# A change to a kernel

A Trainium2 kernel in raw Bass. Each change is traced through the code before it is run; then its result is given, and at the end why.

## The inputs

From the reference program:

~~~python
D_MODEL = 2048
BATCH = 1
SEQ = 256
DEPTH = 1
DEC_BATCH = 8
DEC_SEQ = 8
PAST_LEN = 1024
PAGE_SIZE = 128
ATT_HEADS = 8
HEAD_DIM = 128
ATT_W = ATT_HEADS * HEAD_DIM
SSM_W = D_MODEL - ATT_W
SSM_GROUP = 16
SSM_GROUPS = SSM_W // SSM_GROUP
SSM_STATE = 64
D_FF = 5632
CONV_W = 3
Q_BLOCK = 128
N_MOD = 6
IN_COLS = 3 * ATT_W + SSM_W + 2 * D_MODEL
DN_ALPHA = (2.0 * DEPTH) ** 0.25
DN_BETA = (8.0 * DEPTH) ** -0.25
LN_EPS = 1e-5
SB_BIAS_LO = -7.0
SB_BIAS_HI = -5.0
kernel_name = 'stick_breaking_s5_hybrid_step'
~~~

The reference program's inputs, by name, type and shape:

~~~text
x_prompt: float32 [1, 256, 2048]
x_sample: float32 [8, 8, 2048]
cache_k: float32 [1, 80, 128, 8, 128]
cache_v: float32 [1, 80, 128, 8, 128]
state_ssm_re: float32 [1, 8, 64, 64]
state_ssm_im: float32 [1, 8, 64, 64]
state_conv: float32 [1, 8, 2, 11264]
page_table: int32 [8, 8]
c_prompt: float32 [1, 2048]
c_sample: float32 [8, 2048]
w_ada: float32 [1, 2048, 12288]
b_ada: float32 [1, 12288]
w_in: float32 [1, 2048, 8192]
w_att_br: float32 [1, 1024, 2048]
w_ssm_br: float32 [1, 1024, 2048]
w_out: float32 [1, 2048, 2048]
sb_bias: float32 [1, 8]
ssm_a_re: float32 [1, 64, 64]
ssm_a_im: float32 [1, 64, 64]
ssm_log_dt: float32 [1, 64]
ssm_b_re: float32 [1, 64, 64, 16]
ssm_b_im: float32 [1, 64, 64, 16]
ssm_c_re: float32 [1, 64, 16, 64]
ssm_c_im: float32 [1, 64, 16, 64]
ssm_d: float32 [1, 1024]
w_glu: float32 [1, 1024, 1024]
b_glu: float32 [1, 1024]
ln1_g: float32 [1, 2048]
ln1_b: float32 [1, 2048]
w_up: float32 [1, 2048, 11264]
conv_w: float32 [1, 3, 11264]
conv_b: float32 [1, 11264]
w_down: float32 [1, 5632, 2048]
ln2_g: float32 [1, 2048]
ln2_b: float32 [1, 2048]
~~~

## The kernel

This version passes the check below. Parts that the changes do not touch are left out, as marked.

~~~python
import math
import concourse.bass as bass
from concourse import mybir
P = 128
F32 = mybir.dt.float32
F32R = mybir.dt.float32r
I32 = mybir.dt.int32
ALU = mybir.AluOpType
ACT = mybir.ActivationFunctionType
ds = bass.ds
D = 2048
NP = 256
SB, ST = 8, 8
T = NP + SB * ST
HEADS, HD = 8, 128
AW = HEADS * HD
SW = D - AW
GROUPS, GC, GS = 64, 16, 64
FF = 5632
PAGE, PAGES = 128, 8
KD = D // P
KA = AW // P
JF = FF // P
MODS = 6
NC = 1 + SB
CHUNK = 8
CP = NP // CHUNK
CT = CP + SB
GB = P // GC
# ... lines 30 to 32 left out
SCALE = HD ** -0.5
EXT = 2 + NP + SB * (2 + ST)
QUARTERS = [12, 12, 10, 10]
TWO_PI = (6.28125, 0.0019350051879882812, 2.0 * math.pi - 6.28125 - 0.0019350051879882812)
ROUND = 1.5 * 2.0 ** 23
PI_IN = 3.1415925
# ... lines 39 to 49 stand in the diff
    def mark(self, instruction):
        instruction.then_inc(self.sem, 1)
        if self.index is None:
            self.count += 1
# ... lines 54 to 60 stand in the diff
        self.settle()
def hybrid_step(nc, x_prompt, x_sample, cache_k, cache_v, state_ssm_re, state_ssm_im, state_conv, page_table,
                c_prompt, c_sample, w_ada, b_ada, w_in, w_att_br, w_ssm_br, w_out, sb_bias,
# ... lines 64 to 67 left out
    n_phys = cache_k.shape[1]
    S = {}
    def sem(name):
        S[name] = nc.alloc_semaphore(name)
        return S[name]
    base = (nc.sbuf_base + 127) // 128 * 128
    def at(name, shape, offset, dtype=F32):
        return nc.alloc_sbuf_tensor_at(name, shape, dtype, offset=base + offset)
    CH = T * 4
    small, r_x, r_h = 0, 16384, 16384 + KD * CH
    r_ring = r_h + 2 * KD * CH
    r_split = r_ring + RING * KD * P * 4
    r_u = r_split + 4 * KD * P * 4
    r_q, r_k, r_v = r_u + KA * CH, r_u + 2 * KA * CH, r_u + 3 * KA * CH
    r_vtok = r_v + KA * CH
    r_attl = r_vtok + 3 * AW * 4
    r_tail = r_attl + KA * CH
# ... lines 85 to 87 left out
    ident = at("ident", [P, P], small + 5568)
    mean_of = at("mean_of", [P, P], small + 6080)
    later = at("later", [P, P], small + 6592)
    ones = at("ones", [P, P], small + 7104)
    r_small2 = small + 7616
    masks = at("masks", [P, 384], small + 13312)
    lam8 = at("lam8", [P, 3, GROUPS], small + 14848)
    bias_h = at("bias_h", [P, HEADS], small + 15616)
    sign = at("sign", [P, 2], small + 15648)
    pages = at("pages", [1, SB * PAGES], small + 15680, I32)
    mask_new = at("mask_new", [ST, HEADS * ST], small + 15936)
# ... lines 99 to 103 left out
    projT = at("projT", [P, 4 * KA, T], r_u)
# ... lines 105 to 120 left out
    pows = [at(f"pow{n}", [P, GROUPS, CHUNK + 1], r_u + i * 2304) for i, n in enumerate(("R", "I"))]
    revs = [at(f"rev{n}", [P, GROUPS, CHUNK], r_u + 4608 + i * 2048) for i, n in enumerate(("R", "I"))]
    b1, b2, c1, c2 = (at(n, [P, GROUPS, GC], r_split + i * 4096) for i, n in enumerate(("b1", "b2", "c1", "c2")))
    bb1, bb2, bt = (at(n, [P, GROUPS, GC], r_split + (4 + i) * 4096) for i, n in enumerate(("bb1", "bb2", "bt")))
    V, VT, PT, PX, P_, w1s = (at(n, [P, GB, P], r_u + 8704 + i * 4096)
                              for i, n in enumerate(("V", "VT", "PT", "PX", "Pm", "w1s")))
    o_s = at("o_s", [P, P], r_u + 8704 + 6 * 4096)
# ... lines 128 to 134 stand in the diff
    pz, pe_, pS = (at(n, [P, 384], r_split + 25600 + i * 1536) for i, n in enumerate(("pz", "pe_", "pS")))
    kh = at("kh", [P, NP], r_split + 30208)
    vh = at("vh", [P, 2, HD], r_split + 31232)
    knew = at("knew", [P, HEADS, ST], r_split + 32256)
    bias_q = at("bias_q", [P, HQ], r_split + 32512)
    vnew = at("vnew", [ST, AW], r_small2)
    attH, attL = at("attH", [P, KA, T], r_v, F32R), at("attL", [P, KA, T], r_attl, F32R)
# ... lines 142 to 184 left out
    bank = [nc.alloc_psum_tensor(f"bank{i}", [P, 512], F32) for i in range(8)]
# ... lines 186 to 190 left out
    for name in ("c_landed x_landed params_landed ssm_landed pages_landed silu_ready ident_ready consts_ready "
                 "flipped flips_read ada_free ada_done act_ada prep_act prep_dve v_ready w_flipped w_read "
                 "w1_stored taps_stored p_stored zeros_stored p_ready mod_ready h_ready hi_done split_done chunk_done own_act "
                 "own_dve own_pool ytk_turned proj_ready u_stored v_stored k_stored vtok_read "
                 "head_staged pz_done state_step bias_landed carried w_saved y_saved p_exp_in p_ln p_s p_cs p_arg p_w p_pv att_p knew_staged vnew_landed "
                 "k_flipped kt_dve kt_act scored s_z s_e_in s_ln s_s s_r s_cs s_arg s_w s_pv att_s zn_done "
                 "uraw_landed w1_landed ug_ready w2_ready ug_flipped u_ready g_done g_read h0_landed scanned "
# ... lines 198 to 208 stand in the diff
    FFN = OUT + KD
    stages = [("proj", PROJ, KA, [KD] * 4), ("glu", GLU, KA // 4, [KA] * 4), ("merge", MERGE, KD, [KD, KA, KD, KA]),
              ("out", OUT, KD // 4, [KD] * 4)]
    n0, j0 = FFN, 0
    for q, nj in enumerate(QUARTERS):
        stages.append((f"up{q}", n0, nj // 2, [KD] * 4))
        stages.append((f"down{q}", n0 + 2 * nj, KD // 4, [nj] * 4))
# ... lines 216 to 220 left out
    w_in_d = w_in[0].rearrange("(k p) c -> p k c", p=P)
# ... lines 222 to 228 left out
    def alone(eng):
        eng.sem_inc(S["carried"], 1)
# ... lines 231 to 263 left out
        for first, dst in ((0, stage), (3 * KA, vtok), (2 * KA, stage)):
# ... lines 265 to 275 left out
        for first in (0, 4, 8):
# ... lines 277 to 279 left out
        for first in range(0, SB * 2, 4):
            yield ([(conv_raw[:, first + r, :], 2 * JF) for r in range(4)], P, conv_st[:, first:first + 4, :])
    def rows_out_turns():
        for first in range(0, NC * 2, 4):
# ... lines 284 to 295 left out
    with block:
        @block.sync
        def _(sp):
# ... lines 299 to 315 left out
            with sp.Fori(0, 8) as i:
                for cc in range(4):
                    ada_chunk(i * 4 + cc, cc)
            def load(n, s, K, src):
                sp.wait_ge(S["split_done"], n + 1)
                alone(sp)
# ... lines 322 to 353 stand in the diff
            sp.wait_ge(S["w1_stored"], 16 * BATCHES)
            sp.dma_start(h0raw[:, :, 0, :], state_ssm_re[0].rearrange("b g p -> g b p")).then_inc(S["h0_landed"], 16)
# ... lines 356 to 358 left out
            with sp.Fori(0, BATCHES) as i:
# ... lines 360 to 375 left out
            sp.dma_start(ytk[0:SB * ST, 2, :], y_tok[NP:T]).then_inc(S["ytk_landed"], 16)
            sp.wait_ge(S["y_pre"], KA)
# ... lines 378 to 391 left out
            for q, nj in enumerate(QUARTERS):
                n0 = first_of[f"up{q}"]
                with sp.Fori(0, nj // 2) as i:
                    for cc in range(4):
                        column = (j0 + cc // 2) * P + (cc % 2) * FF
# ... lines 397 to 403 left out
            for o, r in ((conv_prompt[0], 0), (conv_sample[0], 2)):
                n = o.shape[0] * 2
                sp.dma_start(o.rearrange("b i (r c) -> r (b i) c", c=P), rows_t[:, r:r + n, :]).then_inc(S["rows_stored"], 16)
            sp.wait_ge(S["flips_read"], 72)
            sp.dma_start(y_prompt[0].rearrange("(t p) d -> p t d", p=P), ytok[:, 0:2, :]).then_inc(S["y_out"], 16)
            sp.dma_start(y_sample.rearrange("b t d -> (b t) d"), ytok[0:SB * ST, 2, :]).then_inc(S["y_out"], 16)
            sp.wait_ge(S["rows_stored"], 32)
            sp.wait_ge(S["y_out"], 32)
        @block.gpsimd
        def _(pool):
            g = nc.gpsimd
            for name in ("w_saved", "y_saved"):
                pool.sem_inc(S[name], 1)
# ... lines 417 to 440 left out
            with pool.Fori(0, BATCHES) as i:
# ... lines 442 to 459 left out
                pool.sem_inc(S["w_saved"], 1)
                own.end(BATCHES)
            f = 4 + 8 + KD
            def store_rows(prompt, sample, src, name):
                pool.dma_start(prompt.rearrange("(t p) c -> p t c", p=P), src[:, 0:2, :]).then_inc(S[name], 16)
                pool.dma_start(sample, src[0:SB * ST, 2, :]).then_inc(S[name], 16)
# ... lines 466 to 468 left out
            store_rows(v_prompt[0, 0].rearrange("t h d -> t (h d)"), v_sample[0].rearrange("b t h d -> (b t) (h d)"), vtok, "v_stored")
            pool.wait_ge(S["flips_read"], f + 18)
            store_rows(k_prompt[0, 0].rearrange("t h d -> t (h d)"), k_sample[0].rearrange("b t h d -> (b t) (h d)"), stage, "k_stored")
            pool.wait_ge(S["chunk_done"], 2 + GLU)
            own.mark(g.memset(sR[:], 0.0))
            own.mark(g.memset(sz[:], 0.0))
            own.mark(g.memset(se[:], 0.0))
            own.step(g.memset(sS[:], 0.0))
# ... lines 477 to 500 stand in the diff
                pool.wait_ge(S["ug_flipped"], i + 1)
                alone(pool)
                for gg in range(GB):
                    last = g.tensor_copy(Ug[:, gg, :].rearrange("c (s n) -> c s n", n=GC), Uraw[:, :, gg * GC:(gg + 1) * GC])
                last.then_inc(S["ug_ready"], 1)
            pool.wait_ge(S["scanned"], 1)
            y_chunks = y_tok.rearrange("(c s) d -> c s d", s=CHUNK)
            with pool.Fori(0, BATCHES) as i:
# ... lines 509 to 517 left out
                pool.sem_inc(S["y_saved"], 1)
# ... lines 519 to 553 left out
        def _(pe):
            t = nc.tensor
            turned = [0]
            def turn(turns, ready=None):
                for n, (sources, rows, _) in enumerate(turns):
# ... lines 559 to 563 left out
                    for src, w in sources:
                        k = src.shape[0]
                        last = t.transpose(b[0:rows, c:c + w], src, ident[0:k, 0:k])
                        c += w
                    last.then_inc(S["flipped"], 1)
# ... lines 569 to 575 stand in the diff
            turn(setup_turns(), {0: lambda: pe.wait_ge(S["silu_ready"], 1), 1: lambda: pe.wait_ge(S["params_landed"], 9 * 16),
                                 3: lambda: pe.wait_ge(S["ssm_landed"], 11 * 16), 12: lambda: pe.wait_ge(S["x_landed"], 32)})
            def ada_chunk(m, landed, cc):
                pe.wait_ge(S["act_ada"], m + 1)
                b = bank[2 + cc % 2]
                for half in range(2):
                    s = (2 * cc + half) % ADA_RING
                    pe.wait_ge(ada_landed[s], landed)
                    for k in range(KD // 2):
                        last = t.matmul(b[:, 0:NC], ada_ring[s][:, k, :], cT[:, half * 8 + k, :],
                                        start=(half == 0 and k == 0), stop=(half == 1 and k == KD // 2 - 1))
                    last.then_inc(S["ada_free"], 1)
            with pe.Fori(0, 8) as i:
# ... lines 589 to 594 left out
                for gg in range(GB):
                    last = t.matmul(bank[6][:, gg * GC:(gg + 1) * GC], V[:, gg, :],
                                    c1[:, ds(i * GB + gg, 1), :].rearrange("p o n -> p (o n)"), start=True, stop=True)
                last.then_inc(S["w_flipped"], 1)
            def product(n, cc, K, half_n, high, low):
# ... lines 600 to 603 left out
                for k in range(K):
                    t.matmul(acc, a[:, k, :], high[:, k, :], start=(k == 0), stop=False)
                    t.matmul(acc, a[:, k, :], low[:, k, :], start=False, stop=False)
                    last = t.matmul(acc, b[:, k, :], high[:, k, :], start=False, stop=(k == K - 1))
                last.then_inc(S["chunk_done"], 1)
# ... lines 609 to 611 left out
            with pe.Fori(0, KA) as i:
# ... lines 613 to 617 left out
            for a_ in acc_free:
                pe.wait_ge(a_, GLU // 2 + 1)
# ... lines 620 to 632 stand in the diff
                    pe.wait_ge(S["kt_act"], i * PAGES + (p + 2))
                    if p == 0:
                        pe.wait_ge(S["s_e_in"], i + 1)
                    for h in range(HEADS):
                        a = p * HQ + h * ST
# ... lines 638 to 684 stand in the diff
                alone(pe)
                for gg in range(GB):
                    last = t.transpose(bank[4][:, gg * CT:(gg + 1) * CT], Ug[:, gg, :], ident[0:CT, 0:CT])
                last.then_inc(S["ug_flipped"], 1)
# ... lines 689 to 691 left out
                for b, w in ((5, W1), (6, W2)):
                    for gg in range(GB):
                        last = t.matmul(bank[b][:, gg * CT:(gg + 1) * CT], w[:, gg, :],
                                        U[:, ds(i * GB + gg, 1), :].rearrange("p o c -> p (o c)"), start=True, stop=True)
                last.then_inc(S["g_done"], 1)
# ... lines 697 to 702 left out
            with pe.Fori(0, BATCHES) as i:
# ... lines 704 to 707 left out
                for gg in range(GB):
                    o = bank[4 + gg // 4][0:CT, (gg % 4) * P:(gg % 4 + 1) * P]
                    t.matmul(o.rearrange("c (s n) -> c s n", n=GC), Us[:, gg, :], Kt[:, :, gg * GC:(gg + 1) * GC], start=True, stop=False)
                    last = t.matmul(o, Hs[:, gg, :], Pt[:, gg, :], start=False, stop=True)
                last.then_inc(S["y_done"], 1)
            pe.wait_ge(S["y_read"], BATCHES + 1)
            pe.wait_ge(S["ytk_landed"], 32)
            for c in range(KA):
                if c >= 4:
                    pe.wait_ge(S["y_pre"], c - 3)
                for tt in range(3):
                    rows = min(P, T - tt * P)
                    last = t.transpose(bank[4 + c % 4][:, tt * P:tt * P + rows], ytk[0:rows, tt, c * P:(c + 1) * P], ident[0:rows, 0:rows])
                last.then_inc(S["ytk_turned"], 1)
            pe.wait_ge(S["y_ready"], KA)
            passes(pe, "glu", None, 0, lambda i, _: [products(i, GLU, cc, KA, ygH, ygL) for cc in range(4)])
            pe.wait_ge(S["s_ready"], KA)
# ... lines 725 to 728 left out
            def layer_norm(nth):
# ... lines 730 to 732 left out
                last.then_inc(S["mean_done"], 1)
# ... lines 734 to 736 left out
                last.then_inc(S["var_done"], 1)
# ... lines 738 to 755 left out
        def _(act):
# ... lines 757 to 760 left out
            act.sem_inc(S["kt_act"], 1)
            act.sem_inc(S["y_read"], 1)
            for s in acc_free:
                act.sem_inc(s, 1)
            act.dma_start(xrows[:, 0:2, :], x_prompt[0].rearrange("(t p) d -> p t d", p=P)).then_inc(S["x_landed"], 16)
            act.dma_start(xrows[0:SB * ST, 2, :], x_sample.rearrange("b t d -> (b t) d")).then_inc(S["x_landed"], 16)
# ... lines 767 to 774 left out
            act.dma_start(log_dt[:], ssm_log_dt.to_broadcast([P, GROUPS])).then_inc(S["ssm_landed"], 16)
            act.dma_start(bias_h[:], sb_bias.to_broadcast([P, HEADS])).then_inc(S["bias_landed"], 16)
            act.wait_ge(S["angle_ready"], 1)
            a.activation(small64[:, 6, :], small64[:, 4, :], ACT.Sin).then_inc(S["prep_act"], 1)
            a.activation(small64[:, 7, :], small64[:, 4, :], ACT.Sin, scale=0.5).then_inc(S["prep_act"], 1)
            def ada_out(m, cc, credit=2):
                act.wait_ge(S["ada_free"], m * 2 + (ADA_RING + 2))
                a.activation(mod[:, ds(m, 1), :].rearrange("p o c -> p (o c)"), bank[2 + cc % 2][:, 0:NC], ACT.Identity,
                             bias=par[:, ds(m, 1)]).then_inc(S["act_ada"], 1)
# ... lines 784 to 811 left out
            def proj_pass(i, next_ks):
                for cc in range(4):
                    for e in range(2):
                        c2_ = 2 * cc + e
                        if e == 0:
                            wait_product(i, PROJ, cc)
                            a.activation(projT[:, ds(i * 4 + cc, 1), :].rearrange("p o t -> p (o t)"),
                                         bank[cc % 2][:, 0:T], ACT.Copy).then_inc(acc_free[cc % 2], 1)
                            split_ahead(i, PROJ, cc, next_ks, [KD] * 4)
                        ada_out(i * 8 + (2 * KD + c2_), c2_)
            act.wait_ge(S["w1_stored"], 16 * BATCHES)
            act.wait_ge(S["taps_stored"], 16 * BATCHES)
            with act.Fori(0, KA - 1) as i:
# ... lines 825 to 853 stand in the diff
            with act.Fori(0, BATCHES) as i:
                act.wait_ge(S["y_done"], i + 2)
                act.wait_ge(S["y_saved"], i + 1)
                for half in range(2):
                    for g4 in range(4):
                        last = a.activation(Yt[:, :, half * 4 + g4, :],
                                            bank[4 + half][0:CT, g4 * P:(g4 + 1) * P].rearrange("c (s n) -> c s n", n=GC), ACT.Copy)
                last.then_inc(S["y_read"], 1)
# ... lines 862 to 867 left out
            def glu_pass(i, next_ks):
                for cc in range(4):
# ... lines 870 to 873 left out
                    a.activation(gate[cc % 2][:], bank[cc % 2][:, 0:T], ACT.Sigmoid,
                                 bias=par[:, P + 120 + m:P + 121 + m]).then_inc(acc_free[cc % 2], 1)
# ... lines 876 to 885 left out
            act.wait_ge(S["s_ready"], KA)
# ... lines 887 to 896 left out
            for q, nj in enumerate(QUARTERS):
                n0 = first_of[f"up{q}"]
                def up_pass(i, next_ks, n0=n0, conv=conv, q=q):
                    for cc in range(4):
# ... lines 901 to 903 left out
                        a.activation(ext[cc][:, 2:2 + NP], b[:, 0:NP], ACT.Copy).then_inc(S["conv_ev"], 1)
                        tail = ext[cc][:, NP + 2:EXT].rearrange("p (b t) -> p b t", b=SB)
                        a.activation(tail[:, :, 2:2 + ST], samples(b), ACT.Copy).then_inc(acc_free[cc % 2], 1)
# ... lines 907 to 917 left out
        def _(dve):
# ... lines 919 to 924 left out
            MUL, ADD, SUB = ALU.mult, ALU.add, ALU.subtract
# ... lines 926 to 965 left out
            v.tensor_scalar(ang, ang, PI_IN, -PI_IN, ALU.min, ALU.max).then_inc(S["angle_ready"], 1)
# ... lines 967 to 1015 left out
            v.tensor_tensor(bb2[:], bb2[:], bt[:], SUB).then_inc(S["prep_dve"], 1)
# ... lines 1017 to 1031 left out
            def modulate(k, shift, scale, high, low, ready, tmp):
# ... lines 1033 to 1036 left out
                v.tensor_tensor(low[:, k, :], tmp, high[:, k, :].bitcast(F32), SUB).then_inc(ready, 1)
# ... lines 1038 to 1056 left out
            def proj_pass(i, next_ks):
                for cc in range(4):
                    split_ahead(i, PROJ, cc, next_ks, [KD] * 4)
# ... lines 1060 to 1067 left out
            read_turns(turns[0:12])
            dve.wait_ge(S["u_stored"], 32)
# ... lines 1070 to 1122 stand in the diff
                own.mark(v.tensor_scalar(W2[:, :, 0:GS], W1[:, :, GS:P], -1.0, None, MUL))
                v.tensor_copy(W2[:, :, GS:P], W1[:, :, 0:GS]).then_inc(S["w2_ready"], 1)
                dve.wait_ge(S["g_done"], i + 2)
                own.mark(v.tensor_copy(G[:, 0, ds(i * GB, GB), :], bank[5][:, 0:GB * CT].rearrange("p (g c) -> p g c", g=GB)))
                v.tensor_copy(G[:, 1, ds(i * GB, GB), :], bank[6][:, 0:GB * CT].rearrange("p (g c) -> p g c", g=GB)).then_inc(S["g_read"], 1)
                own.end(BATCHES)
# ... lines 1129 to 1134 left out
            with dve.Fori(0, CP) as c:
# ... lines 1136 to 1138 left out
                for half in range(2):
                    own.mark(v.tensor_tensor(t1[:, half, :], state(0, half), l_re, MUL))
                    ins = v.tensor_tensor(t2[:, half, :], state(0, 1 - half), l_neg if half else l_im, MUL)
# ... lines 1142 to 1156 left out
            for c in range(KA):
# ... lines 1158 to 1162 left out
                if c >= 1:
                    dve.wait_ge(S["y_gelu"], c)
                    own.step(v.tensor_copy(ygH[:, c - 1, :], ygl[(c - 1) % 2][:]))
                    v.tensor_tensor(ygL[:, c - 1, :], ygl[(c - 1) % 2][:], ygH[:, c - 1, :].bitcast(F32), SUB).then_inc(S["y_ready"], 1)
# ... lines 1167 to 1169 left out
            v.tensor_tensor(ygL[:, c - 1, :], ygl[(c - 1) % 2][:], ygH[:, c - 1, :].bitcast(F32), SUB).then_inc(S["y_ready"], 1)
            start_stream(GLU, ks_of["glu"])
            for m in range(KA):
                i, cc = m // 4, m % 4
                dve.wait_ge(S["y_ready"], KA)
# ... lines 1175 to 1179 left out
                v.tensor_tensor(sL[:, m, :], part[0][:], sH[:, m, :].bitcast(F32), SUB).then_inc(S["s_ready"], 1)
# ... lines 1181 to 1298 left out
def kernel(**inputs):
# ... lines 1300 to 1304 left out
    for name in _INS:
        a = np.ascontiguousarray(inputs[name])
        arrays[f"in_{name}"] = a
        args.append(nc.dram_tensor(f"in_{name}", a.shape, mybir.dt.from_np(a.dtype), kind="ExternalInput").ap())
    for i, shape in enumerate(_OUTS):
        args.append(nc.dram_tensor(f"out_{i}", shape, F32, kind="ExternalOutput").ap())
# ... lines 1311 to 1313 left out
~~~

## The check

Each version is built for the chip and then run in the instruction-level simulator with its race detector on. The run must end, and the outputs must be finite and agree with the reference within bounds. A version can fail by a data race, a semaphore race, a deadlock, NaN or inf, wrong values, a read of memory that it has not written, or a refusal by the build. The simulator fills memory that was never written with NaN and refuses most reads of bytes that still belong to an earlier tile.

## Change 1, to the kernel above

~~~diff
--- before.py
+++ after.py
@@ -39,11 +39,12 @@
 LOG_2 = (0.693359375, math.log(2.0) - 0.693359375)
 RING = 4
 ADA_RING = 4
+KSLOTS = 4
 class Own:
     def __init__(self, eng, sem):
         self.eng, self.sem, self.count, self.index = eng, sem, 0, None
-    def begin(self, index, per_pass):
-        self.index, self.per_pass, self.k = index, per_pass, 0
+    def begin(self, index, per_pass, first=0):
+        self.index, self.per_pass, self.k, self.first = index, per_pass, 0, first
     def end(self, passes):
         assert self.k == self.per_pass, (self.k, self.per_pass)
         self.count, self.index = self.count + passes * self.per_pass, None
@@ -54,7 +55,7 @@
         else:
             self.k += 1
     def settle(self):
-        at = self.count if self.index is None else self.index * self.per_pass + (self.count + self.k)
+        at = self.count if self.index is None else self.index * self.per_pass + (self.count - self.first * self.per_pass + self.k)
         self.eng.wait_ge(self.sem, at)
     def step(self, instruction):
         self.mark(instruction)
@@ -128,7 +129,7 @@
     vtok = at("vtok", [P, 3, AW], r_vtok)
     stage = at("stage", [P, 3, AW], r_attl)
     vpage = [at(f"vpage{i}", [P, AW], r_ring + i * 4096) for i in range(PAGES)]
-    kpage = [at(f"kpage{i}", [P, AW], r_split + i * 4096) for i in range(2)]
+    kpage = [at(f"kpage{i}", [P, AW], o) for i, o in enumerate((r_split, r_split + 4096, r_tail, r_vtok + 2 * AW * 4))]
     kTp = [at(f"kTp{i}", [P, HEADS, PAGE], r_split + 8192 + i * 4096) for i in range(2)]
     HQ = HEADS * ST
     sz, se, sS, sR = (at(n, [P, PAGES + 1, HQ], r_split + 16384 + i * 2304) for i, n in enumerate(("sz", "se", "sS", "sR")))
@@ -198,11 +199,11 @@
                  "kt_landed pt_landed us_ready y_done y_read y_stored state_stored ytk_landed y_pre y_gelu y_ready "
                  "glu_gate s_ready m_gate m_read merged_ready m_hi m_ready x_pre mean_done centred squared var_done var_ready "
                  "sd_ready rstd_ready normed h2_ready conv_landed halo conv_ev gelu_done f_ready ext_read rows_ready down_ready "
-                 "rows_stored y_out angle_ready").split():
+                 "rows_stored y_out angle_ready bias_spread").split():
         sem(name)
     ring_landed = [sem(f"ring_landed{i}") for i in range(RING)]
     ada_landed = [sem(f"ada_landed{i}") for i in range(ADA_RING)]
-    kpage_landed = [sem(f"kpage_landed{i}") for i in range(2)]
+    kpage_landed = [sem(f"kpage_landed{i}") for i in range(KSLOTS)]
     vpage_landed = [sem(f"vpage_landed{i}") for i in range(PAGES)]
     acc_free = [sem(f"acc_free{i}") for i in range(2)]
     PROJ, GLU, MERGE, OUT = 0, 4 * KA, 5 * KA, 5 * KA + 4 * KD
@@ -322,32 +323,50 @@
                 sp.dma_start(ring[s][:, 0:K, :], src).then_inc(ring_landed[s], 16)
             sp.wait_ge(S["flipped"], 4 + 8 + KD)
             sp.wait_ge(S["zeros_stored"], 16)
-            def proj_pass(i, column):
+            def proj_load(i, cc, column):
+                load(i * 4 + cc, cc, KD, w_in_d[:, :, ds(column + cc * P, P)])
+            def proj_pass(i, column, next_column):
                 for cc in range(4):
-                    load(i * 4 + cc, cc, KD, w_in_d[:, :, ds(column + cc * P, P)])
+                    if cc == 0:
+                        proj_load(i, 3, column)
+                    elif next_column is not None:
+                        proj_load(i + 1, cc - 1, next_column)
                     for a in range(2):
                         ada_chunk(i * 8 + 2 * KD + 2 * cc + a, 2 * cc + a)
-            with sp.Fori(0, 2) as i:
-                proj_pass(i, i * (4 * P) + 3 * AW)
-            with sp.Fori(2, 8) as i:
-                proj_pass(i, i * (4 * P) - 2 * 4 * P)
+            for cc in range(3):
+                proj_load(0, cc, 3 * AW)
+            proj_pass(0, 3 * AW, 3 * AW + 4 * P)
+            proj_pass(1, 3 * AW + 4 * P, 0)
+            with sp.Fori(2, 7) as i:
+                proj_pass(i, i * (4 * P) - 2 * 4 * P, i * (4 * P) - 4 * P)
+            proj_pass(7, 5 * 4 * P, None)
             sp.dma_start(pages[:], page_table.rearrange("b n -> (b n)").unsqueeze(0)).then_inc(S["pages_landed"], 16)
             sp.wait_ge(S["pages_landed"], 16)
             sp.wait_ge(S["chunk_done"], 2 + GLU)
             sp.wait_ge(S["v_stored"], 32)
+            sp.wait_ge(S["k_stored"], 32)
             ck = cache_k[0].rearrange("n t h d -> n t (h d)")
             cv = cache_v[0].rearrange("n t h d -> n t (h d)")
             vs = v_sample[0].rearrange("b t h d -> b t (h d)")
-            with sp.Fori(0, SB) as i:
-                ids = []
+            def page(i, p):
+                return ds(sp.value_load(pages[0:1, ds(i * PAGES + p, 1)], min_val=0, max_val=n_phys - 1), 1)
+            def attend(i, front=True, back=True):
+                j = i - 1
                 for p in range(PAGES):
-                    ids.append(sp.value_load(pages[0:1, ds(i * PAGES + p, 1)], min_val=0, max_val=n_phys - 1))
-                    sp.wait_ge(S["k_flipped"], i * PAGES + p + 1)
-                    sp.dma_start(kpage[p % 2][:], ck[ds(ids[p], 1)].rearrange("n t c -> (n t) c")).then_inc(kpage_landed[p % 2], 16)
-                sp.wait_ge(S["s_pv"], i + 1)
-                sp.dma_start(vnew[:], vs[ds(i, 1)].rearrange("b t c -> (b t) c")).then_inc(S["vnew_landed"], 16)
-                for p in range(PAGES):
-                    sp.dma_start(vpage[p][:], cv[ds(ids[p], 1)].rearrange("n t c -> (n t) c")).then_inc(vpage_landed[p], 16)
+                    if front:
+                        here = page(i, p)
+                        sp.wait_ge(S["k_flipped"], i * PAGES + p + 1)
+                        sp.dma_start(kpage[p % KSLOTS][:], ck[here].rearrange("n t c -> (n t) c")).then_inc(kpage_landed[p % KSLOTS], 16)
+                    if back and p == PAGES // 2 - 1:
+                        sp.wait_ge(S["s_pv"], j + 1)
+                        sp.dma_start(vnew[:], vs[ds(j, 1)].rearrange("b t c -> (b t) c")).then_inc(S["vnew_landed"], 16)
+                    if back and p >= PAGES // 2:
+                        for n in (2 * p - PAGES, 2 * p - PAGES + 1):
+                            sp.dma_start(vpage[n][:], cv[page(j, n)].rearrange("n t c -> (n t) c")).then_inc(vpage_landed[n], 16)
+            attend(0, back=False)
+            with sp.Fori(1, SB) as i:
+                attend(i)
+            attend(SB, front=False)
             sp.wait_ge(S["s_pv"], SB + 1)
             sp.wait_ge(S["att_p"], HEADS + 1)
             sp.wait_ge(S["u_stored"], 32)
@@ -477,24 +496,32 @@
             pool.wait_ge(S["bias_landed"], 16)
             for q in range(ST):
                 last = g.tensor_copy(bias_q[:].rearrange("p (h q) -> p h q", q=ST)[:, :, q], bias_h[:])
-            own.step(last)
-            with pool.Fori(0, SB) as i:
-                own.begin(i, 7)
-                pool.wait_ge(S["p_pv"], i + 1)
-                own.step(g.tensor_copy(kh[:].unsqueeze(1), projT[:, ds(i + 2 * KA, 1), 0:NP]))
-                g.tensor_copy(vh[:], vtok[:, 0:2, ds(i * HD, HD)]).then_inc(S["head_staged"], 1)
-                pool.wait_ge(S["zn_done"], i + 1)
-                g.tensor_copy(knew[:], projT[:, 2 * KA:3 * KA, ds(i * ST + NP, ST)]).then_inc(S["knew_staged"], 1)
-                pool.wait_ge(S["s_s"], i + 1)
-                alone(pool)
-                own.step(g.tensor_copy(sR[:, PAGES - 2, :], sS[:, PAGES - 1, :]))
-                for p in range(PAGES - 3, -1, -1):
-                    ins = g.tensor_tensor(sR[:, p, :], sR[:, p + 1, :], sS[:, p + 1, :], ALU.add)
-                    if p:
-                        own.step(ins)
-                    else:
-                        ins.then_inc(S["s_r"], 1)
-                own.end(SB)
+            last.then_inc(S["bias_spread"], 1)
+            def attend(i, front=True, back=True):
+                j = i - 1
+                if back:
+                    pool.wait_ge(S["p_pv"], j + 1)
+                    own.step(g.tensor_copy(kh[:].unsqueeze(1), projT[:, ds(j + 2 * KA, 1), 0:NP]))
+                    g.tensor_copy(vh[:], vtok[:, 0:2, ds(j * HD, HD)]).then_inc(S["head_staged"], 1)
+                if front:
+                    pool.wait_ge(S["zn_done"], i + 1)
+                    g.tensor_copy(knew[:], projT[:, 2 * KA:3 * KA, ds(i * ST + NP, ST)]).then_inc(S["knew_staged"], 1)
+                if back:
+                    pool.wait_ge(S["s_s"], j + 1)
+                    alone(pool)
+                    own.step(g.tensor_copy(sR[:, PAGES - 2, :], sS[:, PAGES - 1, :]))
+                    for p in range(PAGES - 3, -1, -1):
+                        ins = g.tensor_tensor(sR[:, p, :], sR[:, p + 1, :], sS[:, p + 1, :], ALU.add)
+                        if p:
+                            own.step(ins)
+                        else:
+                            ins.then_inc(S["s_r"], 1)
+            attend(0, back=False)
+            with pool.Fori(1, SB) as i:
+                own.begin(i, 7, first=1)
+                attend(i)
+                own.end(SB - 1)
+            attend(SB, front=False)
             pool.wait_ge(S["s_pv"], SB + 1)
             with pool.Fori(0, BATCHES) as i:
                 pool.wait_ge(S["uraw_landed"], i * 16 + 16)
@@ -569,7 +596,7 @@
                     turned[0] += 1
             pe.sem_inc(S["ada_free"], ADA_RING)
             pe.sem_inc(S["chunk_done"], 2)
-            pe.sem_inc(S["k_flipped"], 2)
+            pe.sem_inc(S["k_flipped"], KSLOTS)
             for name in ("scored", "g_done", "y_done", "ug_flipped", "p_pv", "zn_done", "s_pv", "w_flipped"):
                 pe.sem_inc(S[name], 2 if name == "scored" else 1)
             pe.wait_ge(S["ident_ready"], 1)
@@ -620,13 +647,14 @@
             turn(proj_turns())
             pe.wait_ge(S["consts_ready"], 1)
             pe.wait_ge(S["flips_read"], turned[0])
-            with pe.Fori(0, SB) as i:
+            def attend(i, front=True, back=True):
+                j = i - 1
                 def flip(p):
-                    pe.wait_ge(kpage_landed[p % 2], i * 64 + 16 * (p // 2 + 1))
+                    pe.wait_ge(kpage_landed[p % KSLOTS], i * (16 * PAGES // KSLOTS) + 16 * (p // KSLOTS + 1))
                     pe.wait_ge(S["kt_dve"], i * PAGES + (p + 1))
                     pe.wait_ge(S["kt_act"], i * PAGES + (p + 1))
                     for h in range(HEADS):
-                        last = t.transpose(bank[h // 4][:, (h % 4) * P:(h % 4 + 1) * P], kpage[p % 2][:, h * HD:(h + 1) * HD], ident[:])
+                        last = t.transpose(bank[h // 4][:, (h % 4) * P:(h % 4 + 1) * P], kpage[p % KSLOTS][:, h * HD:(h + 1) * HD], ident[:])
                     last.then_inc(S["k_flipped"], 1)
                 def score(p):
                     pe.wait_ge(S["kt_dve"], i * PAGES + (p + 2))
@@ -638,47 +666,60 @@
                         last = t.matmul(bank[2][:, a:a + ST], kTp[p % 2][:, h, :],
                                         projT[:, KA + h, ds(i * ST + NP, ST)], start=True, stop=True)
                     last.then_inc(S["scored"], 1)
-                flip(0)
-                pe.wait_ge(S["head_staged"], i + 1)
-                pe.wait_ge(S["att_p"], i + 1)
-                q = projT[:, ds(i + KA, 1), :].rearrange("p o t -> p (o t)")
-                t.matmul(bank[4][:, 0:NP], kh[:, 0:P], q[:, 0:NP], start=True, stop=True)
-                t.matmul(bank[4][:, NP:NP + P], kh[:, P:NP], q[:, P:NP], start=True, stop=True).then_inc(S["pz_done"], 1)
-                for p in range(1, PAGES):
-                    flip(p)
-                    score(p - 1)
-                    if p == 3:
-                        pe.wait_ge(S["p_s"], i + 1)
-                        t.matmul(bank[5][:, 0:384], later[:], pS[:], start=True, stop=False)
-                        t.matmul(bank[5][:, P:NP], ones[:], pS[:, NP:NP + P], start=False, stop=True).then_inc(S["p_cs"], 1)
-                    if p == 6:
-                        pe.wait_ge(S["p_w"], i + 1)
-                        t.matmul(bank[4][:, 0:NP], vh[:, 0, :], pe_[:, 0:NP], start=True, stop=False)
-                        t.matmul(bank[4][:, P:NP], vh[:, 1, :], pe_[:, NP:NP + P], start=False, stop=True).then_inc(S["p_pv"], 1)
-                score(PAGES - 1)
-                pe.wait_ge(S["knew_staged"], i + 1)
-                alone(pe)
-                for h in range(HEADS):
-                    last = t.matmul(bank[7][0:ST, h * ST:(h + 1) * ST], knew[:, h, :],
-                                    projT[:, KA + h, ds(i * ST + NP, ST)], start=True, stop=True)
-                last.then_inc(S["zn_done"], 1)
-                pe.wait_ge(S["s_s"], i + 1)
-                t.matmul(bank[3][:], later[:], sS[:, 0:PAGES, :].rearrange("p a c -> p (a c)"), start=True, stop=False)
-                t.matmul(bank[3][:], ones[0:ST, :], sS[0:ST, PAGES:PAGES + 1, :].to_broadcast([ST, PAGES, HQ]), start=False, stop=False)
-                t.matmul(bank[7][0:ST, HQ:2 * HQ], later[0:ST, 0:ST], sS[0:ST, PAGES, :], start=True, stop=True)
-                pe.wait_ge(S["s_r"], i + 1)
-                t.matmul(bank[3][:], ones[:], sR[:, 0:PAGES, :].rearrange("p a c -> p (a c)"), start=False, stop=True).then_inc(S["s_cs"], 1)
-                pe.wait_ge(S["s_w"], i + 1)
-                pe.wait_ge(S["att_s"], i + 1)
-                pe.wait_ge(S["vnew_landed"], i * 16 + 16)
+                def head_scores():
+                    pe.wait_ge(S["head_staged"], j + 1)
+                    pe.wait_ge(S["att_p"], j + 1)
+                    q = projT[:, ds(j + KA, 1), :].rearrange("p o t -> p (o t)")
+                    t.matmul(bank[4][:, 0:NP], kh[:, 0:P], q[:, 0:NP], start=True, stop=True)
+                    t.matmul(bank[4][:, NP:NP + P], kh[:, P:NP], q[:, P:NP], start=True, stop=True).then_inc(S["pz_done"], 1)
+                def sums():
+                    pe.wait_ge(S["p_s"], j + 1)
+                    t.matmul(bank[5][:, 0:384], later[:], pS[:], start=True, stop=False)
+                    t.matmul(bank[5][:, P:NP], ones[:], pS[:, NP:NP + P], start=False, stop=True).then_inc(S["p_cs"], 1)
+                    pe.wait_ge(S["s_s"], j + 1)
+                    t.matmul(bank[3][:], later[:], sS[:, 0:PAGES, :].rearrange("p a c -> p (a c)"), start=True, stop=False)
+                    t.matmul(bank[3][:], ones[0:ST, :], sS[0:ST, PAGES:PAGES + 1, :].to_broadcast([ST, PAGES, HQ]), start=False, stop=False)
+                    t.matmul(bank[7][0:ST, HQ:2 * HQ], later[0:ST, 0:ST], sS[0:ST, PAGES, :], start=True, stop=True)
+                    pe.wait_ge(S["s_r"], j + 1)
+                    t.matmul(bank[3][:], ones[:], sR[:, 0:PAGES, :].rearrange("p a c -> p (a c)"), start=False, stop=True).then_inc(S["s_cs"], 1)
+                def outputs():
+                    pe.wait_ge(S["p_w"], j + 1)
+                    t.matmul(bank[4][:, 0:NP], vh[:, 0, :], pe_[:, 0:NP], start=True, stop=False)
+                    t.matmul(bank[4][:, P:NP], vh[:, 1, :], pe_[:, NP:NP + P], start=False, stop=True).then_inc(S["p_pv"], 1)
+                    pe.wait_ge(S["s_w"], j + 1)
+                    pe.wait_ge(S["att_s"], j + 1)
+                    pe.wait_ge(S["vnew_landed"], j * 16 + 16)
+                    for p in range(PAGES):
+                        pe.wait_ge(vpage_landed[p], j * 16 + 16)
+                    for h in range(HEADS):
+                        o = bank[6][:, h * ST:(h + 1) * ST]
+                        for p in range(PAGES):
+                            t.matmul(o, vpage[p][:, h * HD:(h + 1) * HD], se[:, p, h * ST:(h + 1) * ST], start=(p == 0), stop=False)
+                        last = t.matmul(o, vnew[:, h * HD:(h + 1) * HD], se[0:ST, PAGES, h * ST:(h + 1) * ST], start=False, stop=True)
+                    last.then_inc(S["s_pv"], 1)
                 for p in range(PAGES):
-                    pe.wait_ge(vpage_landed[p], i * 16 + 16)
-                for h in range(HEADS):
-                    o = bank[6][:, h * ST:(h + 1) * ST]
-                    for p in range(PAGES):
-                        t.matmul(o, vpage[p][:, h * HD:(h + 1) * HD], se[:, p, h * ST:(h + 1) * ST], start=(p == 0), stop=False)
-                    last = t.matmul(o, vnew[:, h * HD:(h + 1) * HD], se[0:ST, PAGES, h * ST:(h + 1) * ST], start=False, stop=True)
-                last.then_inc(S["s_pv"], 1)
+                    if front:
+                        flip(p)
+                    if back and p == 0:
+                        head_scores()
+                    if front and p:
+                        score(p - 1)
+                    if back and p == 4:
+                        sums()
+                    if back and p == 7:
+                        outputs()
+                if front:
+                    score(PAGES - 1)
+                    pe.wait_ge(S["knew_staged"], i + 1)
+                    alone(pe)
+                    for h in range(HEADS):
+                        last = t.matmul(bank[7][0:ST, h * ST:(h + 1) * ST], knew[:, h, :],
+                                        projT[:, KA + h, ds(i * ST + NP, ST)], start=True, stop=True)
+                    last.then_inc(S["zn_done"], 1)
+            attend(0, back=False)
+            with pe.Fori(1, SB) as i:
+                attend(i)
+            attend(SB, front=False)
             pe.wait_ge(S["att_s"], SB + 1)
             with pe.Fori(0, BATCHES) as i:
                 pe.wait_ge(S["ug_ready"], i + 1)
@@ -825,29 +866,33 @@
                 proj_pass(i, [KD] * 4)
             proj_pass(KA - 1, None)
             act.wait_ge(S["flips_read"], 4 + 8 + KD + 18)
-            with act.Fori(0, SB) as i:
+            def attend(i, front=True, back=True):
+                j = i - 1
                 def read_page(p):
-                    act.wait_ge(S["k_flipped"], i * PAGES + (p + 3))
+                    act.wait_ge(S["k_flipped"], i * PAGES + (p + KSLOTS + 1))
                     act.wait_ge(S["scored"], i * PAGES + (p + 1))
                     a.activation(kTp[p % 2][:, 4:8, :].rearrange("p h k -> p (h k)"), bank[1][:], ACT.Copy).then_inc(S["kt_act"], 1)
-                read_page(0)
-                read_page(1)
-                act.wait_ge(S["p_exp_in"], i + 1)
-                own.begin(i, 2)
-                own.step(a.activation(pe_[:], pe_[:], ACT.Exp))
-                a.activation(pe_[:], pe_[:], ACT.Ln, bias=1.0).then_inc(S["p_ln"], 1)
-                for p in (2, 3, 4):
-                    read_page(p)
-                act.wait_ge(S["p_arg"], i + 1)
-                a.activation(pe_[:], pe_[:], ACT.Exp).then_inc(S["p_w"], 1)
-                for p in (5, 6, 7):
-                    read_page(p)
-                act.wait_ge(S["s_e_in"], i + 2)
-                own.step(a.activation(se[:], se[:], ACT.Exp))
-                a.activation(se[:], se[:], ACT.Ln, bias=1.0).then_inc(S["s_ln"], 1)
-                act.wait_ge(S["s_arg"], i + 1)
-                a.activation(se[:], se[:], ACT.Exp).then_inc(S["s_w"], 1)
-                own.end(SB)
+                for p in range(PAGES):
+                    if front:
+                        read_page(p)
+                    if back and p == 1:
+                        act.wait_ge(S["s_e_in"], j + 2)
+                        own.mark(a.activation(se[:], se[:], ACT.Exp))
+                        act.wait_ge(S["p_exp_in"], j + 1)
+                        own.step(a.activation(pe_[:], pe_[:], ACT.Exp))
+                        a.activation(pe_[:], pe_[:], ACT.Ln, bias=1.0).then_inc(S["p_ln"], 1)
+                        a.activation(se[:], se[:], ACT.Ln, bias=1.0).then_inc(S["s_ln"], 1)
+                    if back and p == 5:
+                        act.wait_ge(S["p_arg"], j + 1)
+                        a.activation(pe_[:], pe_[:], ACT.Exp).then_inc(S["p_w"], 1)
+                        act.wait_ge(S["s_arg"], j + 1)
+                        a.activation(se[:], se[:], ACT.Exp).then_inc(S["s_w"], 1)
+            attend(0, back=False)
+            with act.Fori(1, SB) as i:
+                own.begin(i, 2, first=1)
+                attend(i)
+                own.end(SB - 1)
+            attend(SB, front=False)
             with act.Fori(0, BATCHES) as i:
                 act.wait_ge(S["ug_flipped"], i + 2)
                 a.activation(U[:, ds(i * GB, GB), :].rearrange("p g c -> p (g c)"), bank[4][:, 0:GB * CT], ACT.Copy).then_inc(S["u_ready"], 1)
@@ -1070,53 +1115,67 @@
             read_turns(turns[12:])
             dve.wait_ge(S["k_stored"], 32)
             dve.wait_ge(S["bias_landed"], 16)
+            dve.wait_ge(S["bias_spread"], 1)
             new = sS[0:ST, PAGES, :]
-            with dve.Fori(0, SB) as i:
-                own.begin(i, 10)
+            def attend(i, front=True, back=True):
+                j = i - 1
                 def read_page(p):
-                    dve.wait_ge(S["k_flipped"], i * PAGES + (p + 3))
+                    dve.wait_ge(S["k_flipped"], i * PAGES + (p + KSLOTS + 1))
                     dve.wait_ge(S["scored"], i * PAGES + (p + 1))
                     v.tensor_copy(kTp[p % 2][:, 0:4, :].rearrange("p h k -> p (h k)"), bank[0][:]).then_inc(S["kt_dve"], 1)
-                read_page(0)
-                dve.wait_ge(S["pz_done"], i + 1)
-                own.step(v.tensor_scalar(pz[:], bank[4][:, 0:384], SCALE, bias_h[:, ds(i, 1)], MUL, ADD))
-                v.scalar_tensor_tensor(out=pe_[:], in0=pz[:], scalar=-1.0, in1=pz[:], op0=MUL, op1=ALU.min).then_inc(S["p_exp_in"], 1)
-                read_page(1)
-                read_page(2)
-                dve.wait_ge(S["p_ln"], i + 1)
-                own.step(v.scalar_tensor_tensor(out=pS[:], in0=pz[:], scalar=0.0, in1=pe_[:], op0=ALU.max, op1=ADD))
-                v.scalar_tensor_tensor(out=pS[:], in0=masks[:], scalar=1.0, in1=pS[:], op0=ADD, op1=MUL).then_inc(S["p_s"], 1)
-                read_page(3)
-                read_page(4)
-                dve.wait_ge(S["p_cs"], i + 1)
-                own.step(v.tensor_tensor(pz[:], pz[:], bank[5][:, 0:384], SUB))
-                v.scalar_tensor_tensor(out=pe_[:], in0=masks[:], scalar=1e30, in1=pz[:], op0=MUL, op1=ADD).then_inc(S["p_arg"], 1)
-                for p in (5, 6, 7):
-                    read_page(p)
-                dve.wait_ge(S["p_pv"], i + 2)
-                o = bank[4][:, 0:NP].unsqueeze(1)
-                own.step(v.tensor_copy(attH[:, ds(i, 1), 0:NP], o))
-                v.tensor_tensor(attL[:, ds(i, 1), 0:NP], o, attH[:, ds(i, 1), 0:NP].bitcast(F32), SUB).then_inc(S["att_p"], 1)
-                dve.wait_ge(S["scored"], i * PAGES + (PAGES + 2))
-                own.mark(v.scalar_tensor_tensor(out=sz[:, 0:PAGES, :], in0=bank[2][:].rearrange("p (a c) -> p a c", a=PAGES), scalar=SCALE,
-                                                in1=bias_q[:].unsqueeze(1).to_broadcast([P, PAGES, HQ]), op0=MUL, op1=ADD))
-                dve.wait_ge(S["zn_done"], i + 2)
-                own.step(v.scalar_tensor_tensor(out=sz[0:ST, PAGES, :], in0=bank[7][0:ST, 0:HQ], scalar=SCALE, in1=bias_q[0:ST, :], op0=MUL, op1=ADD))
-                v.scalar_tensor_tensor(out=se[:], in0=sz[:], scalar=-1.0, in1=sz[:], op0=MUL, op1=ALU.min).then_inc(S["s_e_in"], 1)
-                dve.wait_ge(S["s_ln"], i + 1)
-                own.step(v.scalar_tensor_tensor(out=sS[:], in0=sz[:], scalar=0.0, in1=se[:], op0=ALU.max, op1=ADD))
-                v.scalar_tensor_tensor(out=new, in0=mask_new[:], scalar=1.0, in1=new, op0=ADD, op1=MUL).then_inc(S["s_s"], 1)
-                dve.wait_ge(S["s_cs"], i + 1)
-                own.mark(v.tensor_tensor(se[:, 0:PAGES, :], sz[:, 0:PAGES, :], bank[3][:].rearrange("p (a c) -> p a c", a=PAGES), SUB))
-                own.step(v.tensor_tensor(sz[0:ST, PAGES, :], sz[0:ST, PAGES, :], bank[7][0:ST, HQ:2 * HQ], SUB))
-                v.scalar_tensor_tensor(out=se[0:ST, PAGES, :], in0=mask_new[:], scalar=1e30, in1=sz[0:ST, PAGES, :], op0=MUL, op1=ADD)\
-                    .then_inc(S["s_arg"], 1)
-                dve.wait_ge(S["s_pv"], i + 2)
-                o = bank[6][:, 0:HQ].rearrange("p (h q) -> p h q", q=ST)
-                cols = ds(i * ST + NP, ST)
-                own.step(v.tensor_copy(attH[:, :, cols], o))
-                v.tensor_tensor(attL[:, :, cols], o, attH[:, :, cols].bitcast(F32), SUB).then_inc(S["att_s"], 1)
-                own.end(SB)
+                def scores():
+                    dve.wait_ge(S["scored"], j * PAGES + (PAGES + 2))
+                    own.mark(v.scalar_tensor_tensor(out=sz[:, 0:PAGES, :], in0=bank[2][:].rearrange("p (a c) -> p a c", a=PAGES), scalar=SCALE,
+                                                    in1=bias_q[:].unsqueeze(1).to_broadcast([P, PAGES, HQ]), op0=MUL, op1=ADD))
+                    dve.wait_ge(S["zn_done"], j + 2)
+                    own.step(v.scalar_tensor_tensor(out=sz[0:ST, PAGES, :], in0=bank[7][0:ST, 0:HQ], scalar=SCALE, in1=bias_q[0:ST, :], op0=MUL, op1=ADD))
+                    v.scalar_tensor_tensor(out=se[:], in0=sz[:], scalar=-1.0, in1=sz[:], op0=MUL, op1=ALU.min).then_inc(S["s_e_in"], 1)
+                def head_scores():
+                    dve.wait_ge(S["pz_done"], j + 1)
+                    own.step(v.tensor_scalar(pz[:], bank[4][:, 0:384], SCALE, bias_h[:, ds(j, 1)], MUL, ADD))
+                    v.scalar_tensor_tensor(out=pe_[:], in0=pz[:], scalar=-1.0, in1=pz[:], op0=MUL, op1=ALU.min).then_inc(S["p_exp_in"], 1)
+                def softplus():
+                    dve.wait_ge(S["s_ln"], j + 1)
+                    own.mark(v.scalar_tensor_tensor(out=sS[:], in0=sz[:], scalar=0.0, in1=se[:], op0=ALU.max, op1=ADD))
+                    dve.wait_ge(S["p_ln"], j + 1)
+                    own.step(v.scalar_tensor_tensor(out=pS[:], in0=pz[:], scalar=0.0, in1=pe_[:], op0=ALU.max, op1=ADD))
+                    v.scalar_tensor_tensor(out=new, in0=mask_new[:], scalar=1.0, in1=new, op0=ADD, op1=MUL).then_inc(S["s_s"], 1)
+                    v.scalar_tensor_tensor(out=pS[:], in0=masks[:], scalar=1.0, in1=pS[:], op0=ADD, op1=MUL).then_inc(S["p_s"], 1)
+                def log_weights():
+                    dve.wait_ge(S["p_cs"], j + 1)
+                    own.step(v.tensor_tensor(pz[:], pz[:], bank[5][:, 0:384], SUB))
+                    v.scalar_tensor_tensor(out=pe_[:], in0=masks[:], scalar=1e30, in1=pz[:], op0=MUL, op1=ADD).then_inc(S["p_arg"], 1)
+                    dve.wait_ge(S["s_cs"], j + 1)
+                    own.mark(v.tensor_tensor(se[:, 0:PAGES, :], sz[:, 0:PAGES, :], bank[3][:].rearrange("p (a c) -> p a c", a=PAGES), SUB))
+                    own.step(v.tensor_tensor(sz[0:ST, PAGES, :], sz[0:ST, PAGES, :], bank[7][0:ST, HQ:2 * HQ], SUB))
+                    v.scalar_tensor_tensor(out=se[0:ST, PAGES, :], in0=mask_new[:], scalar=1e30, in1=sz[0:ST, PAGES, :], op0=MUL, op1=ADD)\
+                        .then_inc(S["s_arg"], 1)
+                def outputs():
+                    dve.wait_ge(S["p_pv"], j + 2)
+                    o = bank[4][:, 0:NP].unsqueeze(1)
+                    own.step(v.tensor_copy(attH[:, ds(j, 1), 0:NP], o))
+                    v.tensor_tensor(attL[:, ds(j, 1), 0:NP], o, attH[:, ds(j, 1), 0:NP].bitcast(F32), SUB).then_inc(S["att_p"], 1)
+                    dve.wait_ge(S["s_pv"], j + 2)
+                    o = bank[6][:, 0:HQ].rearrange("p (h q) -> p h q", q=ST)
+                    cols = ds(j * ST + NP, ST)
+                    own.step(v.tensor_copy(attH[:, :, cols], o))
+                    v.tensor_tensor(attL[:, :, cols], o, attH[:, :, cols].bitcast(F32), SUB).then_inc(S["att_s"], 1)
+                steps = {0: scores, 3: softplus, 5: log_weights} if back else {}
+                for p in range(PAGES):
+                    if p in steps:
+                        steps[p]()
+                    if front:
+                        read_page(p)
+                    if back and p == 0:
+                        head_scores()
+                if back:
+                    outputs()
+            attend(0, back=False)
+            with dve.Fori(1, SB) as i:
+                own.begin(i, 10, first=1)
+                attend(i)
+                own.end(SB - 1)
+            attend(SB, front=False)
             with dve.Fori(0, BATCHES) as i:
                 dve.wait_ge(S["w1_landed"], i * 16 + 16)
                 own.begin(i, 2)
~~~

### Trace

1. Hunks in order.
 - `KSLOTS = 4`; `Own.begin` takes `first`, and `settle` subtracts `first * per_pass`.
 - `kpage` grows from two slots to four, at `r_split`, `r_split + 4096`, `r_tail` and `r_vtok + 2 * AW * 4`.
 - New semaphore `bias_spread`; four `kpage_landed`.
 - SP: weight loads run three chunks ahead, a `k_stored` wait is added, and page loads are rearranged.
 - Pool, PE, ACT, DVE: the loop becomes `attend(0, back=False)`, trips 1..7, `attend(SB, front=False)`, with the back half on `j = i - 1`. `k_flipped` starts at 4.

2. `Own`. Pool marks per trip: `kh` 1, first `sR` copy 1, p = 5..1 gives 5, total 7. ACT: `se` Exp and `pe_` Exp, 2. DVE: scores 2, head 1, softplus 2, log_weights 3, outputs 2, total 10. All match the `begin` arguments. Trip 1 settles at `7 + count - 7 + k = count + k`; trip 7 at `count + 42 + k`. `end(SB - 1)` adds 49, and the last `attend` uses the plain count. `attend(0)` marks nothing. The counts agree.

3. New slots. CH = 1280. The offsets run r_x 16384, r_h 36864, r_ring 77824, r_split 110592, r_u 143360, r_v 174080, r_vtok 184320, r_attl 196608, r_tail 206848. Slot 2 ends at 210944, against about 212992 usable by the Trainium skill's SBUF page, so 2048 bytes remain before whatever `base` takes. The value of `nc.sbuf_base` is not printed.

4. Do the new slots hit live data? `stage` is 12288 bytes at 196608 and ends at 208896, so slot 2 overlaps its last 2048 bytes. The stores that read `stage` end with `k_stored`, and SP now has `sp.wait_ge(S["k_stored"], 32)`. Slot 3 is `vtok[:, 2, :]`; its reader is the v store, covered by `v_stored` 32, while `vh` copies only `vtok[:, 0:2, ...]`. `attL` is 10240 bytes and ends exactly at r_tail. Other tenants of r_tail, if any, are in left-out lines.

5. Weight prefetch. Pass i loads chunk (i,3) at cc 0 and (i+1, cc-1) afterwards. Columns: pass 0 at 3072, pass 1 at 3584, pass 2 at 0, pass 7 at 2560, equal to the old formula 7·512 − 1024. Chunks number 3 + 7·4 + 1 = 32. `load` still waits `split_done >= n + 1`, so slot reuse keeps its gate. Can SP block itself? At (i, cc 1) it needs the split of chunk 4i, which ACT and DVE reach ahead of product 4i, using ada chunks of pass i-1, already issued. The initial credit line is not printed; a gate of n+1 over four slots implies four.

6. K pages. With 4 initial, load n waits `n + 1`: loads 0..3 are free, and load 4 needs flip 0, the reader of slot 0. `read_page` waits `n + 5`, meaning flip n is done. `flip` waits `i * 32 + 16 * (p // 4 + 1)`: p=0 at i=0 gives 16, p=4 gives 32, i=1 p=0 gives 48. Each slot has two loads a trip and only one in flight, so the Trainium skill's DMA warning about two transfers sharing a semaphore is respected.

7. Can the five streams deadlock in trip i (1..7)? PE: flip0, pz, flip1, score0, ..., flip4, score3, sums, flip5, score4, flip6, score5, flip7, score6, outputs, score7, zn.
 - DVE `scores` needs score7 and zn of j, from the previous trip; then read0, then pz. score0 needs `s_e_in >= i + 1`, given by `scores`.
 - ACT after read1 needs `s_e_in` and `p_exp_in`; the latter follows pz, issued before flip1. It supplies `p_ln` and `s_ln`.
 - DVE softplus comes before read3, so score3 and sums can go on. Pool gives `s_r` from `s_s`.
 - log_weights follows read4 and needs sums, which precedes flip5. ACT read5 needs flip5, which of the reads needs only those up to read4. flip6 needs DVE read5, after log_weights.
 - ACT then makes `p_w` and `s_w` before read6; flip7 needs read6; outputs follows.
 - DVE read7 precedes its outputs, so score7 can run.
No cycle appears.

8. SP in that trip: at p=3 it waits `s_pv >= j + 1`, namely outputs of j-1, executed in PE trip i-1, whose V pages SP issued in its own trip i-1. V pairs (0,1), (2,3), (4,5), (6,7) go at p 4..7, where K loads need only flips 0..3, ahead of outputs. The last `attend(8)` waits `s_pv >= 8` and loads V of 7. The old ring bytes under `vpage` stay behind `chunk_done` 2+GLU.

9. PSUM banks. Bank 2: score0 of i waits `s_e_in`, after DVE's settled read. Bank 4: pv waits `p_w`, after pz was read; the next pz waits `att_p >= j + 1`. Bank 3: sums of j+1 needs `s_s` of j+1, later in DVE order than its settled read. Bank 5: the same through `p_s`. Bank 6 waits `att_s`. Bank 7 is the risk, since zn of i and the new-token sum share it: zn comes after outputs, which waited `s_w`, hence `s_arg`, hence DVE's settled read of columns 64..127. Columns 0..63 were read before `s_e_in`.

10. SBUF reuse across stages. `se`, `sz`, `pz`, `pe_` are rewritten by DVE for j+1 only after its outputs waited `p_pv` and `s_pv` of j. `sS` and `sR`: the readers finish by `s_cs`, which DVE awaited before the next softplus. `knew` waits `zn_done >= i + 1`; `kh`, `vh` wait `p_pv >= j + 1`. In ACT, `own.mark` on `se` and `own.step` on `pe_` settle both before either Ln. In softplus the step settles `sS` before `new` is multiplied in place.

11. `bias_q`: the removed `own.step(last)` leaves no Pool reader. Its DVE reader is covered by `dve.wait_ge(S["bias_spread"], 1)`. The memsets of `sz`, `se`, `sS`, `sR` were settled before that increment, so rows 8..127 of page 8 hold zeros before the first read.

12. After the loop, `s_pv >= SB + 1` is PE's last attention increment, and SP also keeps its `att_p` wait. Reuse of these regions stays ordered. Operand shapes and engines are those of the old instructions.

13. No fault found in the printed lines. The riskiest access is `kpage[2]` over the end of `stage`, closed by `sp.wait_ge(S["k_stored"], 32)`; what remains is unseen tenants of r_tail and the space limit. The forecast is that it passes.

Verdict before the run: it passes the check (chance of passing: 80 in 100).

### Result

The version passed the check.

## Why change 1 passed

A near version failed with a data race:

~~~text
RaceCondition: Single-core race (core 0)
READ(bias_q_136) without proper synchronization with prior op WRITE(bias_q_136) which is Pool instruction #80, but this READ is only synchronized with Pool instructions through #66.
Prior Instruction I-1997 :  PL TensorCopy wait:S[bias_landed]>=16 out=[dt.float32@bias_q_136_set:[[64, 128], [8, 8]]] in=[dt.float32@bias_h_58_set:[[8, 128], [1, 8]]] 
[cut]
~~~

From that version to this one:

~~~diff
--- before.py
+++ after.py
@@ -200,5 +200,5 @@
                  "glu_gate s_ready m_gate m_read merged_ready m_hi m_ready x_pre mean_done centred squared var_done var_ready "
                  "sd_ready rstd_ready normed h2_ready conv_landed halo conv_ev gelu_done f_ready ext_read rows_ready down_ready "
-                 "rows_stored y_out angle_ready").split():
+                 "rows_stored y_out angle_ready bias_spread").split():
         sem(name)
     ring_landed = [sem(f"ring_landed{i}") for i in range(RING)]
@@ -497,5 +497,5 @@
             for q in range(ST):
                 last = g.tensor_copy(bias_q[:].rearrange("p (h q) -> p h q", q=ST)[:, :, q], bias_h[:])
-            own.step(last)
+            last.then_inc(S["bias_spread"], 1)
             def attend(i, front=True, back=True):
                 j = i - 1
@@ -1116,4 +1116,5 @@
             dve.wait_ge(S["k_stored"], 32)
             dve.wait_ge(S["bias_landed"], 16)
+            dve.wait_ge(S["bias_spread"], 1)
             new = sS[0:ST, PAGES, :]
             def attend(i, front=True, back=True):
~~~

The change moves the first DVE read of `bias_q` ahead of everything that used to order it. In the old loop, Pool's `own.step(last)` settled the copies. Pool then raised `head_staged`, PE waited on it before `pz_done`, and DVE waited on `pz_done` before reaching `bias_q`.

Now `scores()` opens the first trip's back half, before `head_scores()`. Its first `scalar_tensor_tensor` reads `bias_q` after only `dve.wait_ge(S["scored"], j * PAGES + (PAGES + 2))`. PE issues those scores of `attend(0, back=False)` before its wait on `knew_staged`; the wait on `zn_done`, which would carry Pool's progress, comes after the read.

The near version kept `own.step(last)`, which makes only Pool wait. Its message names a write of `bias_q` by Pool instruction #80 and a reader synchronized only through #66. The reader is likely that first instruction, since the printed message is cut. The passing version puts `then_inc(S["bias_spread"], 1)` on the last copy, and DVE has `dve.wait_ge(S["bias_spread"], 1)` before any trip.

The deciding rule is in the message and in the Trainium skill's overview: engines run independently and only semaphores order them. A wait on an engine's own semaphore publishes nothing to another engine.

The trace in hindsight. The forecast was right. Step 11 decided it, closing the `bias_q` read with `bias_spread`. It does not say why a wait became necessary: `scores()` now precedes the `pz_done` wait. Step 13 ranks `kpage[2]` as riskiest, while the near version's run shows `bias_q` was the place that broke.

Recounted: 7, 2 and 10 marks, `r_tail` 206848, slot end 210944, 32 weight chunks, page waits 16, 32 and 48, and the orders in steps 7 to 9.

Step 3's space limit, step 4's other tenants of `r_tail`, step 5's split credit and step 12's later reuse rested on left-out lines. The pass settles those doubts for the checker; the chip was not run.

To carry over. When software pipelining moves a consumer earlier in its loop, retrace the first trip's read of each buffer set up once before the loop by another engine. Check that a wait before that read still leads back to the writer, since the writer's wait on its own semaphore does not order the reader.
